# Two-layer transformer trunk: gated FFNs, rotary attention, RMS norms, final norm

A Trainium2 kernel in Tile, and a series of changes to it. Each change is traced through the code, then its result is given.

The kernel runs 256 tokens through two layers, each with a gated FFN, an attention mixer and a second gated FFN, and ends with a final norm. The weights and activations of the products are split into a high and a low `F32R` part, ScalarE making the high part and VectorE the low part, and TensorE multiplies them into the PSUM tags "acc" (5 slots) and "tr" (3 slots). In the down projections `quartered` replaces the plain block products of some pairs of row blocks by seven products of blocks and block sums. In the mixers `Agenda` interleaves projections, head transposes, scores, softmax and value products by a clock that `projections` advances by 0.68 per product. This clock fixes the order of the code, while data dependencies, and the slots of each tag taken in order of first write, order the engines.

## The inputs

The reference program's inputs, by name, type and shape:

~~~text
x: float32 [1, 256, 1024]
ffn1_norm: float32 [2, 1024]
ffn1_w_gate: float32 [2, 1024, 2816]
ffn1_w_up: float32 [2, 1024, 2816]
ffn1_w_down: float32 [2, 2816, 1024]
mix_norm: float32 [2, 1024]
ffn2_norm: float32 [2, 1024]
ffn2_w_gate: float32 [2, 1024, 2816]
ffn2_w_up: float32 [2, 1024, 2816]
ffn2_w_down: float32 [2, 2816, 1024]
a_w_qkv: float32 [1, 1024, 3072]
a_w_o: float32 [1, 1024, 1024]
kv_norm: float32 [1024]
kv_w: float32 [1024, 2048]
b_w_q: float32 [1, 1024, 1024]
b_w_o: float32 [1, 1024, 1024]
final_norm: float32 [1024]
~~~

## The kernel

This version passes the check below. Parts that the changes do not touch are left out, as marked.

~~~python
from contextlib import ExitStack
import numpy as np
import concourse.bass as bass
import concourse.tile as tile
from concourse import mybir
from concourse.masks import make_identity
from concourse._compat import with_exitstack
F32 = mybir.dt.float32
F32R = mybir.dt.float32r
AF = mybir.ActivationFunctionType
ALU = mybir.AluOpType
P = 128
S = 256
NT = S // P
D = 1024
KD = D // P
F = 2816
KF = F // P
H = 16
DH = 64
HG = 4
NG = H // HG
ROT = 16
HALF = ROT // 2
Q = 32
LEAD = 4
EPS = 1e-6
SCALE = DH ** -0.5
BIG = 1e30
GAINS = [("ffn1_norm", 0), ("mix_norm", 0), ("ffn2_norm", 0), ("kv_norm", None),
         ("ffn1_norm", 1), ("mix_norm", 1), ("ffn2_norm", 1)]
LAST_O = ("o", H // 2 - 1)
GX = len(GAINS) * KD
HOMES = ("mk", "gf", "qk", "qk", "pT", "kx6", "kx4", "kx2", "kx0")
# ... lines 35 to 56 left out
def trunk(ctx: ExitStack, tc: tile.TileContext, a: dict, out: bass.AP):
    nc = tc.nc
    PS = bass.MemoryType.PSUM
    const = ctx.enter_context(tc.tile_pool(name="const", bufs=1))
    rawp = ctx.enter_context(tc.tile_pool(name="rawp", bufs=5))
    wp = ctx.enter_context(tc.tile_pool(name="wp", bufs=7))
    xp = ctx.enter_context(tc.tile_pool(name="xp", bufs=1))
    ap_ = ctx.enter_context(tc.tile_pool(name="ap", bufs=22))
    ep = ctx.enter_context(tc.tile_pool(name="ep", bufs=5))
    pp = ctx.enter_context(tc.tile_pool(name="pp", bufs=2))
    sp = ctx.enter_context(tc.tile_pool(name="sp", bufs=4))
    accp = ctx.enter_context(tc.tile_pool(name="accp", bufs=5, space=PS))
    trp = ctx.enter_context(tc.tile_pool(name="trp", bufs=3, space=PS))
    aside = ctx.enter_context(tc.tile_pool(name="aside", bufs=1, space=bass.MemoryType.DRAM))
    def atile(shape, dt=F32, name="a"):
        return ap_.tile(shape, dt, tag="a", name=name)
    def acc(name):
        return accp.tile([P, 512], F32, tag="acc", name=name)
    def flat(ap):
        return ap.rearrange("p c n -> p (c n)")
    def parts_of(hi, lo, src, scale=1.0, later=None):
        def rest():
            if isinstance(scale, float):
                return first, nc.vector.tensor_sub(lo, src, hi.bitcast(F32))
            return first, nc.vector.scalar_tensor_tensor(lo, src, scale, hi.bitcast(F32), op0=ALU.mult, op1=ALU.subtract)
        first = nc.scalar.activation(hi, src, AF.Copy, scale=scale)
        (later or (lambda call: call()))(rest)
    def etile(name, dt=F32):
        return ep.tile([P, S], dt, tag="e", name=name)
    def trt(name):
        return trp.tile([P, 512], F32, tag="tr", name=name)
    both = const.tile([P, GX + KD * S], F32, name="gains_hT")
    gT, hT = both[:, :GX], both[:, GX:].rearrange("p (k s) -> p k s", s=S)
    def load_x(engine, k, end):
        cols = slice(GX + k * S if k else 0, GX + end * S)
        engine.dma_start(both[:, cols], a["gains_xT"][:, cols])
    early = rawp.tile([P, 2, 2, 512], F32, tag="raw", name="raw_0")
# ... lines 94 to 101 left out
    mean = const.tile([P, 1], F32, name="mean")
    nc.vector.memset(mean, 1.0 / D)
    expo = const.tile([P, 1], F32, name="expo")
    nc.vector.memset(expo, -0.5)
    def table(func, after):
        scrap = sp.tile([P, 1], F32, tag="scrap", name="scrap")
        nc.scalar.activation(scrap, after, func, scale=0.0)
    table(AF.Silu, expo)
    ident = const.tile([P, P], F32, name="ident")
    make_identity(nc, ident)
    blocks_mean = const.tile([P, P], F32, name="blocks_mean")
    same = const.tile([P, Q], F32, name="same")
# ... lines 114 to 119 left out
    rot = const.tile([P, NT, 2, ROT], F32, name="rot")
    def load_mask(i):
        mask = xp.tile([P, 3 * P], F32, tag="mk", name=f"mask_{i}")
        nc.sync.dma_start(mask, a["masks"][i])
        return mask
    marks, loads = {}, []
    def queued(p):
        stack = ExitStack()
        for ins in marks.get(p, ()):
            stack.enter_context(tc.issue_after(ins.ins))
        return stack
    def unit(name, k, n, srcs, behind=()):
        raw = rawp.tile([P, k, n], F32, tag="raw", name=f"raw_{name}")
# ... lines 133 to 136 left out
        for j in range(0, k, 1024 // n):
            kk = min(1024 // n, k - j)
            wh = wp.tile([P, kk, n], F32R, tag="wh", name=f"wh_{name}_{j}")
            wl = wp.tile([P, kk, n], F32R, tag="wl", name=f"wl_{name}_{j}")
# ... lines 141 to 147 left out
    def rows(w, k0, k, c0, n):
        return w[k0 * P:(k0 + k) * P, c0:c0 + n].rearrange("(k p) n -> p k n", p=P)
# ... lines 150 to 167 left out
    def gain(k, gi, name, tag="x"):
        if tag == "x":
            if k % 2 == 0:
                twos[name] = xp.tile([P, 2, 2, S], F32R, tag=f"xx{k // 2}", name=f"x_{name}_{k}")
            x = twos[name][:, k % 2]
        else:
            x = xp.tile([P, 2, S], F32R, tag=f"{tag}{k}", name=f"x_{name}_{k}")
# ... lines 175 to 177 left out
    def by_token(xs):
        return [lambda k, t=t: tuple(xs[k][:, i, t * P:(t + 1) * P] for i in range(2)) for t in range(NT)]
    class Norm:
        def __init__(self, gi, name):
            self.gi, self.name, self.x, self.late, self.col, self.row = gi, name, [], [], None, None
        def block(self, k):
            self.scale(k)
            self.square(k)
        def scale(self, k):
            self.x.append(gain(k, self.gi, self.name))
        def square(self, k):
            if k % 2:
                self.two_squares(k - 1)
        def two_squares(self, k):
# ... lines 192 to 197 left out
            if k == KD - 2:
                self.ss = sp.tile([P, S], F32, tag="ss", name=f"ss_{self.name}", bufs=1)
                nc.vector.tensor_add(self.ss, self.two[:, 0], self.two[:, 1])
        def finish(self):
# ... lines 202 to 204 left out
            v = sp.tile([P, NT], F32, tag="var", name=f"v_{self.name}")
            marks[self.name] = [nc.vector.tensor_scalar_add(v, ps[:, :NT], EPS)]
            r = sp.tile([P, NT], F32, tag="rms", name=f"c_{self.name}")
            nc.gpsimd.tensor_tensor(r, v, expo.to_broadcast([P, NT]), op=ALU.pow)
            self.col = [r[:, t:t + 1] for t in range(NT)]
        def fold(self):
            turned = etile(f"t_{self.name}")
            nc.vector.transpose(turned, self.ss)
            self.part = sp.tile([P, S // Q], F32, tag="part", name=f"part_{self.name}")
            nc.vector.tensor_reduce(self.part, turned.rearrange("p (c j) -> p c j", j=Q), axis=mybir.AxisListType.X,
                                    op=ALU.add)
        def gather(self):
            ps = trt(f"row_{self.name}")[:, :S // Q]
            nc.tensor.matmul(ps, blocks_mean, self.part, start=True, stop=True)
            v = sp.tile([P, S // Q], F32, tag="vars", name=f"w_{self.name}")
            marks[self.name] = [nc.vector.tensor_scalar_add(v, ps, EPS)]
            self.root = sp.tile([P, S // Q], F32, tag="root", name=f"d_{self.name}")
            nc.gpsimd.tensor_tensor(self.root, v, expo.to_broadcast([P, S // Q]), op=ALU.pow)
        def total(self):
            def small(n):
                return sp.tile([P, S // Q], F32, tag="small", name=f"{n}_{self.name}", bufs=6)
# ... lines 226 to 234 left out
        def rooted(self):
            self.root = sp.tile([P, S // Q], F32, tag="root", name=f"d_{self.name}")
            nc.gpsimd.tensor_tensor(self.root, self.var, expo.to_broadcast([P, S // Q]), op=ALU.pow)
        def columns(self):
            r = sp.tile([P, NT], F32, tag="rms", name=f"c_{self.name}")
# ... lines 240 to 243 left out
        def no_product(self):
            self.fold()
            self.total()
            self.rooted()
            self.columns()
        def halved(self):
            half = sp.tile([P, NT], F32, tag="half", name=f"h_{self.name}")
            for t in range(NT):
                nc.gpsimd.tensor_scalar(half[:, t:t + 1], self.col[t], 0.5, None, op0=ALU.mult)
            return [half[:, t:t + 1] for t in range(NT)]
        def spread(self):
            self.row = sp.tile([P, S], F32, tag="row", name=f"r_{self.name}", bufs=1)
            nc.vector.transpose(self.row.rearrange("p (c j) -> p c j", j=Q),
                                self.root.rearrange("p (c o) -> p c o", o=1).to_broadcast([P, S // Q, Q]))
        def xs(self):
            return by_token(self.x)
    class Agenda:
        def __init__(self):
            self.now, self.calls = 0.0, []
        def after(self, wait, call, *args):
            self.calls.append((self.now + wait, call, args))
            self.calls.sort(key=lambda c: c[0])
        def soon(self, call):
            self.after(0.7, call)
        def run_next(self):
            at, call, args = self.calls.pop(0)
            self.now = max(self.now, at)
            call(*args)
# ... lines 272 to 279 left out
    class Pieces:
        def __init__(self, specs, beside):
            self.specs, self.raws, self.parts, self.rest, self.behind = specs, [], [], [], None
            self.beside = list(beside)
        def load(self, u):
            while len(self.raws) <= min(u, len(self.specs) - 1):
                name, k, n, srcs = self.specs[len(self.raws)]
                raw = rawp.tile([P, k, n], F32, tag="raw", name=f"raw_{name}")
# ... lines 288 to 292 left out
        def split(self, i):
            end = 2 * len(self.specs)
            while len(self.parts) <= min(i, end - 1):
                m = len(self.parts)
                u, j = divmod(m, 2)
                self.load(u + 2)
                name, k, n, _ = self.specs[u]
                k //= 2
                raw = self.raws[u][:, j * k:j * k + k]
                wh, wl = [wp.tile([P, k, n], F32R, tag=tag, name=f"{tag}_{name}_{j}") for tag in ("wh", "wl")]
                nc.scalar.activation(wh, raw, AF.Copy)
                self.parts.append([(wh[:, r, :], wl[:, r, :]) for r in range(k)])
                self.rest.append(lambda wl=wl, raw=raw, wh=wh: nc.vector.tensor_sub(wl, raw, wh.bitcast(F32)))
                with queued(self.behind):
                    while len(self.rest) > (m < end - 1):
                        self.rest.pop(0)()
        def __getitem__(self, i):
            return self.get(i)
        def get(self, i, lead=LEAD):
            self.split(i + lead)
            return self.parts[i]
    def joined(ac, name, s=None):
        s = etile(f"j_{name}") if s is None else s
        nc.scalar.activation(s, ac[:, S:], AF.Copy)
        nc.vector.tensor_add(s, ac[:, :S], s)
        return s
# ... lines 319 to 327 left out
    def ffn_blocks(name, wg, wu, norm, first=None, beside=(), sums=None, queue=()):
        blocks, pairs, rest = [], {}, []
        def weights(f, n):
            j = 2 * f + 2 * (n == "u")
            return unit(f"{name}_{n}{f}", KD, S, [(None, rows(wu if n == "u" else wg, 0, KD, f * P, S))], queue[j:j + 2])
        def both(f, pair):
            acs = [acc(f"{name}_{n}{f}") for n in "gu"]
            cols = slice(f % 2 * P, (f % 2 + 1) * P)
            products_t(acs, [[(wh[:, cols], wl[:, cols]) for wh, wl in w] for w in pair], norm.x, True, True)
            return acs
        def four(f, pair):
            acs = [(trt if n == "u" and (i or f % 4) else acc)(f"{name}_{n}{f + i}") for n in "gu" for i in range(2)]
            cols = [slice(i * P, (i + 1) * P) for i in range(2)]
            products_t(acs, [[(wh[:, c], wl[:, c]) for wh, wl in w] for w in pair for c in cols], norm.x, True, True)
            return acs
        def close(f, gate, up, g=None, u=None):
            g = joined(gate, f"{name}_g{f}") if g is None else g
            nc.vector.tensor_mul(g, g, norm.row)
            nc.scalar.activation(g, g, AF.Silu)
            u = joined(up, f"{name}_u{f}") if u is None else u
            pair = f // 2
            if sums is not None and pair in sums:
                if f % 2 == 0:
                    pairs[pair] = atile([P, 2, S], name=f"act2_{name}_{f}")
                prod = pairs[pair][:, f % 2]
            else:
                prod = g
            nc.vector.tensor_mul(prod, g, u)
            x = atile([P, 2, S], F32R, name=f"act_{name}_{f}")
            parts_of(x[:, 0], x[:, 1], prod)
            while rest:
                rest.pop(0)()
            if prod is not g and f % 2:
                rest.extend(quarter_sums(pairs.pop(pair), *sums[pair], f"{name}_{f}"))
            blocks.append(x)
            latest.append(x)
# ... lines 364 to 375 left out
        def early_joined(f, acs):
            return (f, *acs, *[joined(ac, f"{name}_{n}{f}", atile([P, 2, S], name=f"j_{name}_{n}{f}")[:, 0])
                               for n, ac in zip("gu", acs)])
        def opening():
            acs = [[(trt if 2 * i + j < 3 else acc)(f"{name}_{n}{i}") for j, n in enumerate("gu")] for i in range(4)]
            parts = []
            def split(raw, k, cols=slice(0, 512), by=2):
                wh, wl = parts[k]
                for i in range(0, 2, by):
                    nc.scalar.activation(wh[:, i:i + by, cols], raw[:, i:i + by, cols], AF.Copy)
                nc.vector.tensor_sub(wl[:, :, cols], raw[:, :, cols], wh[:, :, cols].bitcast(F32))
# ... lines 387 to 392 left out
            for k in range(KD):
                if k % 2 == 0:
                    raws = rawp.tile([P, 2, 2, 512], F32, tag="raw", name=f"raw_{k}") if k else early
                raw = raws[:, k % 2]
                parts.append([wp.tile([P, 2, 512], F32R, tag=tag, name=f"{tag}_0_{k}") for tag in ("wh", "wl")])
# ... lines 398 to 451 left out
    def left_sums(pairs, homes):
        sums, halves = {}, []
        assert len(pairs) <= len(homes)
        for i, home in zip(pairs, homes):
            if home in ("mk", "gf"):
                parts = xp.tile([P, 2, 512], F32R, tag=home, name=f"left_{i}")
                sums[i] = (parts[:, 0], parts[:, 1])
            elif home == "qk":
                if not halves:
                    both = ap_.tile([P, 2, 2, 512], F32R, tag=home, name=f"left_{i}", bufs=2)
                    halves += [both[:, 0], both[:, 1]]
                parts = halves.pop(0)
                sums[i] = (parts[:, 0], parts[:, 1])
            elif home == "pT":
                sums[i] = tuple(pp.tile([P, 512], F32R, tag=home, name=f"left_{i}_{j}") for j in range(2))
            else:
                sums[i] = tuple(xp.tile([P, 512], F32R, tag=f"{home[:2]}{int(home[2]) + j}", name=f"left_{i}_{j}")
                                for j in range(2))
        return sums
    latest = []
    class RightSums:
        def __init__(self, name, w, groups):
            self.kept, self.copies, self.moves = {}, [], []
            rows_of = w.rearrange("(i k p) (c n) -> k c p i n", k=2, p=P, n=512)
            for pairs in groups:
                m, step = len(pairs), max(pairs[-1] - pairs[0], 1)
                home = aside.tile([P, m, 4, 512], F32, tag=f"right_{name}{pairs[0]}", name=f"right_{name}{pairs[0]}")
# ... lines 479 to 482 left out
                self.kept.update({i: home[:, j] for j, i in enumerate(pairs)})
        def copy(self):
            if self.copies:
                with tc.issue_after(loads[-1].ins):
                    nc.sync.dma_start(*self.copies.pop(0))
        def add(self):
            if self.moves:
                to, of = self.moves.pop(0)
                nc.gpsimd.dma_start(to, of, accum_op=ALU.add)
        def paced(self):
            scrap = sp.tile([P, 1], F32, tag="scrap", name="scrap")
            mark = nc.gpsimd.tensor_copy(scrap, latest[-1][:, 0, 0:1].bitcast(F32))
            with tc.issue_after(mark.ins):
                self.add()
    class MadeSums:
        def __init__(self, name, w, pairs):
            home = aside.tile([P, len(pairs), 4, 512], F32, tag=f"made_{name}", name=f"made_{name}")
            self.w, self.name, self.todo, self.ready = w, name, list(enumerate(pairs)), []
            self.home, self.kept = home, {i: home[:, j] for j, i in enumerate(pairs)}
# ... lines 502 to 517 left out
    def made(sums, loads_at, makes_at):
        calls = {}
        for at in loads_at:
            calls.setdefault(at, []).append(sums.load)
        for at in makes_at:
            calls.setdefault(at, []).insert(0, sums.make)
        return {at: lambda run=run: [call() for call in run] for at, run in calls.items()}
    def spaced(copies, adds):
        calls = {}
        for at, sums in copies:
            calls.setdefault(at, []).append(sums.copy)
        for at, sums in adds:
            calls.setdefault(at, []).append(sums.paced)
        return {at: lambda run=run: [call() for call in run] for at, run in calls.items()}
    def together(*tables):
        calls = [dict(enumerate(t)) if not isinstance(t, dict) else t for t in tables]
        def run(f):
            for t in calls:
                if f in t:
                    t[f]()
        return [lambda f=f: run(f) for f in range(KF // 2)]
    def ffn(name, layer, which, norm, after, first=None, beside=(), homes=HOMES, fast=(), queue=(), kept={}, calls={}):
        wg, wu, wd = (a[f"ffn{which}_w_{n}"][layer] for n in ("gate", "up", "down"))
        sums = left_sums(fast, homes)
        blocks = ffn_blocks(name, wg, wu, norm, first, together(beside, calls), sums, queue)
        if which == 1:
            table(AF.Exp, blocks[-1][:, 0, 0:1].bitcast(F32))
        down(f"{name}_d", wd, blocks, sums, kept, norm.halved(), after)
    def quartered(name, w, acts, sums, kept, collected, tail=2):
        blocks = [[tuple(x[:, i, t * P:(t + 1) * P] for i in range(2)) for x in acts] for t in range(NT)]
        c11, c12, m1, m5, m7 = [acc(f"dn_{name}_{n}") for n in ("11", "12", "m1", "m5", "m7")]
        c21, m6, c22 = [trt(f"dn_{name}_{n}") for n in ("21", "m6", "22")]
        begun = set()
        def add(n, ac, x, ws, last=False):
            product([ac], *x, [ws], n not in begun, last)
            begun.add(n)
        def split(n, src):
            k = src.shape[1]
            wh, wl = [wp.tile([P, k, 512], F32R, tag=tag, name=f"{tag}_{name}_{n}") for tag in ("wh", "wl")]
            nc.scalar.activation(wh, src, AF.Copy)
            nc.vector.tensor_sub(wl, src, wh.bitcast(F32))
            return [(wh[:, i, :], wl[:, i, :]) for i in range(k)]
        def load(i):
            raw = rawp.tile([P, 4, 512], F32, tag="raw", name=f"raw_{name}_{i}")
            if i in kept:
                nc.sync.dma_start(raw[:, :2], rows(w, 2 * i, 2, 0, 512))
                nc.sync.dma_start(raw[:, 2], w[(2 * i + 1) * P:(2 * i + 2) * P, 512:])
                right = rawp.tile([P, 4, 512], F32, tag="raw", name=f"raw_{name}_{i}r")
                nc.sync.dma_start(right, kept[i])
                b11, b21 = split(f"{i}a", raw[:, :2])
                b22, = split(f"{i}b", raw[:, 2:3])
                ta, tc = split(f"{i}c", right[:, :2])
                td, tb = split(f"{i}d", right[:, 2:])
                return b11, b21, b22, ta, tc, tb, td
            nc.sync.dma_start(raw.rearrange("p (k c) n -> p k (c n)", k=2), rows(w, 2 * i, 2, 0, D))
            if i not in sums:
                return split(f"{i}a", raw[:, :2]) + split(f"{i}b", raw[:, 2:])
            n = 2 * (sorted(set(sums) - set(kept)).index(i) % 2 if name != "f21_d" else 0)
            ac, bd = [xp.tile([P, 2, 512], F32, tag=f"xx{n + j}", name=f"sum_{name}_{i}{('ac', 'bd')[j]}") for j in range(2)]
            nc.vector.tensor_add(ac, raw[:, 0::3], raw[:, 1:2].to_broadcast([P, 2, 512]))
            nc.vector.tensor_add(bd[:, 0], ac[:, 0], raw[:, 3])
            nc.vector.tensor_add(bd[:, 1], bd[:, 0], raw[:, 2])
            b11, b21 = split(f"{i}a", raw[:, 0::2])
            b22, = split(f"{i}b", raw[:, 3:])
            ta, tc = split(f"{i}c", ac)
            tb, td = split(f"{i}d", bd)
            return b11, b21, b22, ta, tc, tb, td
        def fast(i, ws):
# ... lines 586 to 589 left out
            for n, ac, left, right in (("1", m1, x[0][0], b11), ("11", c11, x[0][1], b21), ("12", c12, l3, b22),
                                       ("5", m5, l5, ta), ("7", m7, l7, tc), ("6", m6, l6, tb),
                                       ("21", c21, x[1][1], td)):
                add(n, ac, left, right, last and len(n) == 1)
        def collect():
            a, b, c, d = [atile([P, 512], name=f"co_{name}_{n}") for n in "abcd"]
# ... lines 596 to 598 left out
            nc.vector.tensor_sub(b, b, m5)
            nc.vector.scalar_tensor_tensor(d, m5, -1.0, c, op0=ALU.mult, op1=ALU.subtract)
            return [[a, b], [c, d]]
        quarters = [[("11", c11), ("12", c12)], [("21", c21), ("22", c22)]]
        pairs = KF // 2
        ahead, held = [load(0)], []
        for i in range(pairs):
# ... lines 606 to 608 left out
            if i in sums:
                fast(i, ws)
                if i == max(sums):
                    collected(collect())
            elif i < pairs - tail:
                for k in range(2):
                    for t in range(NT):
                        for c in range(2):
                            add(*quarters[t][c], blocks[t][2 * i + k], ws[2 * k + c])
            else:
                held += [(2 * i + k, ws[2 * k:2 * k + 2]) for k in range(2)]
        def close(t, c, cols=slice(0, 512), ac=None, between=None):
            n = quarters[t][c][0] if ac is None else "end"
            whole = quarters[t][c][1] if ac is None else ac
            to = whole[:, :cols.stop - cols.start]
            for j, (k, ws) in enumerate(held):
                add(n, to, blocks[t][k], tuple(v[:, cols] for v in ws[c]), k == KF - 1)
                if between is not None and j == len(held) - 2:
                    between()
            return whole
        return close
    def down(name, w, acts, sums, kept, cols, norm):
        outs = []
        def collected(shared):
            for t in range(NT):
                for part in shared[t]:
                    nc.scalar.activation(part, part, AF.Copy, scale=cols[t])
            outs.extend(shared)
        close = quartered(name, w, acts, sums, kept, collected)
        def turn(c, half):
            tr = trt(f"dt_{name}_{c}_{half}")
# ... lines 640 to 646 left out
            for i in range(2):
                norm.block(d + i)
        def turn_first():
            for half in range(2):
                turn(0, half)
        for c in range(2):
            for t in range(NT):
                ac = close(t, c, between=turn_first if (t, c) == (0, 1) else None)
                nc.vector.scalar_tensor_tensor(outs[t][c], ac, cols[t], outs[t][c], op0=ALU.mult, op1=ALU.add)
        norm.late += [lambda half=half: turn(1, half) for half in range(2)]
    def down_last(name, w, acts, sums, kept, h, cols, part, after):
        def collected(shared):
            for t in range(NT):
                for c in range(2):
                    nc.vector.scalar_tensor_tensor(h[t][c], shared[t][c], cols[t], h[t][c], op0=ALU.mult, op1=ALU.add)
        close = quartered(name, w, acts, sums, kept, collected)
        for t in range(NT):
            for c in range(2):
                n = 512 if (t, c) != (1, 1) else S
                ac = close(t, c, slice(0, n))
                nc.vector.scalar_tensor_tensor(h[t][c][:, :n], ac[:, :n], cols[t], h[t][c][:, :n], op0=ALU.mult, op1=ALU.add)
                part(t, slice(c * 512, c * 512 + n))
            if t:
                end = close(1, 1, slice(S, 512), acc(f"dn_{name}_end")[:, :S])
                hc = h[1][1][:, S:]
                nc.vector.scalar_tensor_tensor(hc, end, cols[t], hc, op0=ALU.mult, op1=ALU.add)
                part(t, slice(512 + S, 1024), True)
            after(t)
    def out_t(name, pieces, base, blocks, norm, queue, tail=3):
        accs = [acc(f"ot_{name}_{i}") for i in range(KD // 2)]
        def step(i, k, ws):
            wh, wl = ws
            for j in range(2):
                d = slice((2 * i + j) * P, (2 * i + j + 1) * P)
                ac = accs[i][:, j * S:(j + 1) * S]
                hi, lo = blocks[k][:, 0, :], blocks[k][:, 1, :]
                nc.tensor.matmul(ac, wh[:, d], hi, start=k == 0 and j == 0, stop=False)
                nc.tensor.matmul(ac, wh[:, d], lo, start=False, stop=False)
                nc.tensor.matmul(ac, wl[:, d], hi, start=False, stop=k == KD - 1 and j == 1)
        for k in range(KD - tail):
            with queued(queue.get(k)):
# ... lines 688 to 705 left out
    def rotate(v, t, name):
# ... lines 707 to 709 left out
        ta = sp.tile([P, n, ROT], F32, tag="rota", name=f"ra_{name}", bufs=2)
        tb = sp.tile([P, n, ROT], F32, tag="rotb", name=f"rb_{name}", bufs=2)
# ... lines 712 to 715 left out
    def attention(agenda, operands, mask, name, blocks, idle):
# ... lines 717 to 719 left out
        def scores(pairs):
# ... lines 721 to 735 left out
            for n, (to, (p, i)) in enumerate(zip(ps, heads)):
                nm = sp.tile([P, NT], F32, tag="nm", name=f"nm_{name}{p}_{i}", bufs=8)
                ls = sp.tile([P, NT], F32, tag="ls", name=f"ls_{name}{p}_{i}", bufs=8)
# ... lines 739 to 747 left out
        def soften(sm, nm, ls):
            for t, seg in enumerate(segs):
                nc.scalar.activation(sm[:, seg], sm[:, seg], AF.Exp, bias=nm[:, t:t + 1], scale=-1.0,
                                     accum_out=ls[:, t:t + 1])
            agenda.after(1.3, scale, sm, ls)
# ... lines 753 to 760 left out
        def turned(p, i, n):
            if n == 0:
                trs[p, i] = trt(f"pt_{name}{p}_{i}")
            nc.tensor.transpose(trs[p, i][:, n * P:(n + 1) * P], sms[p, i][:, n * P:(n + 1) * P], ident)
        def turn(p, i, begun=0):
# ... lines 766 to 768 left out
            pT = pTs[p, i] = pp.tile([P, 2, 3 * P], F32R, tag="pT", name=f"pT_{name}{p}_{i}")
            hi = nc.scalar.activation(pT[:, 0], tr, AF.Copy)
            def rest():
                marks[p] = [hi, nc.vector.tensor_sub(pT[:, 1], tr, pT[:, 0].bitcast(F32))]
# ... lines 773 to 799 left out
        def values_on(p):
            values(p, True)
        def close(p, s, acs):
            for own, ac in zip(owns, acs):
                nc.vector.tensor_add(s[own], ac[:DH], s[own])
            x = atile([P, 2, S], F32R, name=f"oT_{name}{p}")
            def split():
                parts_of(x[:, 0], x[:, 1], s, later=lambda low: agenda.soon(lambda: marks.update({("o", p): low()})))
            agenda.soon(split)
            agenda.after(1.5, arrived, x)
        def arrived(x):
            blocks.append(x)
            if len(blocks) == KD:
                table(AF.Silu, x[:, 0, 0:1].bitcast(F32))
        return scores, turn, values, values_on
    def mixer(name, segs, plan, wo, mask, after, queue={}, beside=(), idle={}, far=(), by_kind=False, waits=(9.0, 6.0)):
        n = HG * DH
        blocks, heads, qks, vss = [], {}, {}, {}
        park = aside.tile([Q, 2 * D // Q, NT, P], F32, tag=f"park_{name}", name=f"park_{name}")
# ... lines 819 to 836 left out
        for norm in {id(norm): norm for norm, _, _ in segs}.values():
            for i in range(len(norm.late)):
                agenda.after(1.5 + 0.5 * i, lambda norm=norm: norm.late.pop(0)())
            if norm.col is None:
                agenda.after(8.7 if norm is segs[0][0] else 14.0, column, norm)
        scores, turn, values, values_on = attention(agenda, lambda g: (qks[g], vss.get(g)), mask, name, blocks, idle)
        def turns(p):
            for i in range(2):
                turn(p, i)
        def turn_in(g, t):
            if t == 0:
                qks[g] = ap_.tile([P, 2, 4, NT, P], F32R, tag="qk", name=f"qk_{name}{g}", bufs=2)
            tr = trt(f"qt_{name}{g}_{t}")
            for i, kind in enumerate("qk"):
                s = heads[kind, g, t].rearrange("p a b -> p (a b)")
                for k in range(2):
                    at = (2 * i + k) * P
                    nc.tensor.transpose(tr[:, at:at + P], s[:, k * P:(k + 1) * P], ident)
            parts_of(*[qks[g][:, i, :, t, :] for i in range(2)], tr.rearrange("p (k n) -> p k n", n=P), later=agenda.soon)
            if t == NT - 1:
                for wait, step, p in plan[g]:
                    agenda.after(wait, {"s": scores, "t": turns, "v": values, "vt": values_on}[step], p)
        def block_of(kind, g):
            k = "qk".index(kind)
            return P // DH * HG * (k * NG + g if by_kind else 2 * g + k)
        def sent(t, rt, spans):
            tt = atile([P, rt.shape[-1]], name=f"tt_{name}{spans[0][1]}_{t}")
            nc.vector.transpose(tt, rt)
            def store():
                for at, block, c in spans:
                    for q in range(P // Q):
                        own = slice(q * Q, (q + 1) * Q)
                        nc.sync.dma_start(park[:, block:block + c // Q, t, own],
                                          tt[own, at:at + c].rearrange("i (n j) -> i n j", j=Q))
            agenda.after(1.5, store)
        def fetch(g):
            raws = []
            for kind in "qk":
                raw = atile([P, 2, NT * P], name=f"qkT_{name}{kind}{g}")
                first = block_of(kind, g)
                for q in range(P // Q):
                    nc.sync.dma_start(raw[q * Q:(q + 1) * Q],
                                      park[:, first + q:first + P // DH * HG:P // Q].rearrange("i b t n -> i b (t n)"))
                raws.append(raw)
            agenda.after(waits[1], divide, g, raws)
        def divide(g, raws):
            qks[g] = ap_.tile([P, 2, 4, NT, P], F32R, tag="qk", name=f"qk_{name}{g}", bufs=2)
            for i, raw in enumerate(raws):
                parts_of(*[flat(qks[g][:, h, 2 * i:2 * i + 2].rearrange("p b t n -> p b (t n)")) for h in range(2)],
                         flat(raw), later=agenda.soon)
            for wait, step, p in plan[g]:
                agenda.after(wait, {"s": scores, "t": turns, "v": values, "vt": values_on}[step], p)
        def evacuate(i, t, r, ac, parts):
            at, turned, spans = 0, [], []
            wide = sum(c for kind, _, _, c, _ in parts if kind != "v")
            if wide:
                rt = atile([P, wide // DH, DH], name=f"rt_{name}{i}_{t}")
                nc.scalar.activation(flat(rt), ac[:, :wide], AF.Copy, scale=r)
                agenda.soon(lambda: rotate(rt, t, f"{name}{i}_{t}"))
            for kind, _, _, c, first in parts:
                for j in range(c // n):
                    src = ac[:, at:at + n]
                    if kind == "v":
                        v = atile([P, HG, 2, DH], F32R, name=f"vs_{name}{first + j}_{t}")
                        vss.setdefault(first + j, []).append(v)
                        parts_of(v[:, :, 0], v[:, :, 1], src.rearrange("p (j d) -> p j d", d=DH), r, later=agenda.soon)
                    else:
                        heads[kind, first + j, t] = rt[:, at // DH:at // DH + HG]
                        if first + j in far:
                            block = block_of(kind, first + j)
                            if spans and spans[-1][1] + spans[-1][2] // Q == block:
                                spans[-1][2] += n
                            else:
                                spans.append([at, block, n])
                        turned.append(first + j)
                    at += n
            if spans:
                agenda.after(1.6, sent, t, flat(rt), spans)
            for g in sorted(set(turned)):
                if ("q", g, t) in heads and ("k", g, t) in heads:
                    if g not in far:
                        agenda.after(4.4 - 0.8 * t if i == 0 else 3.2, turn_in, g, t)
                    elif t == NT - 1:
                        agenda.after(waits[0], fetch, g)
        def projections():
            for i, (norm, x, parts) in enumerate(segs):
                acs = [acc(f"{''.join(part[0] for part in parts)}_{name}{i}_{t}") for t in range(NT)]
                for k0 in range(0, KD, 4):
                    for t in range(NT):
                        for k in range(k0, k0 + 4):
                            w = pieces[4 * i + k // 2][k % 2]
                            product([acs[t]], *x[t](k), [w], k == 0, k == KD - 1)
                            yield 0.68
                        if k0 + 4 == KD:
                            agenda.after(0.6 if norm.col is None else 0.0,
                                         lambda t=t, i=i, norm=norm, ac=acs[t], parts=parts:
                                         evacuate(i, t, norm.col[t], ac, parts))
        agenda.run(projections())
        agenda.run(out_t(f"{name}o", pieces, base, blocks, after, queue))
    def first(k):
        if k % 2 == 0:
            load_x(nc.sync, k, k + 2 if k else 1)
        n0.scale(k)
    n0, n1, n2 = Norm(0, "n0"), Norm(1, "n1"), Norm(2, "n2")
    n3, n5, n6 = Norm(4, "n3"), Norm(5, "n5"), Norm(6, "n6")
    f10, f20, f11, f21 = [RightSums(name, w, groups) for name, w, groups in (
        ("f10_d", a["ffn1_w_down"][0], ((1, 3), (5, 7))),
        ("f20_d", a["ffn2_w_down"][0], ((2, 4), (6, 8))),
        ("f11_d", a["ffn1_w_down"][1], ((1, 3), (5, 7))),
        ("f21_d", a["ffn2_w_down"][1], ((1, 2), (4, 5), (7, 8))))]
    calls_f10 = spaced([(at, f10) for at in (2, 2, 3, 3, 4, 4, 5, 5)], [(at, f10) for at in (3, 4, 5, 6, 7, 8, 9, 9)])
    ffn("f10", 0, 1, n0, n1, first, fast=(1, 2, 3, 4, 5, 6, 7), kept=f10.kept, calls=calls_f10)
    nc.sync.dma_start(rot, a["rot"].rearrange("t p c n -> p t c n"))
    mask = load_mask(0)
    xs = n1.xs()
    w, n = a["a_w_qkv"][0], HG * DH
    qk = [(n1, xs, [("q", w, g * n, n, g), ("k", w, H * DH + g * n, n, g)]) for g in range(NG)]
    v = [(n1, xs, [("v", w, 2 * H * DH + g * n, 2 * n, g)]) for g in (0, 2)]
    def steps(g, first, *at):
        return [(first, "s", (2 * g, 2 * g + 1))] + [(wait, step, 2 * g + i)
                                                     for wait, step, i in zip(at, "tvtv", (0, 0, 1, 1))]
    def joined_steps(g, first, *at):
        return [(first, "s", (2 * g, 2 * g + 1))] + [(wait, step, 2 * g + i)
                                                     for wait, step, i in zip(at, ("t", "vt", "v"), (0, 0, 1))]
    def ending(at, apart=2.6):
        return [(at, "t", 4)] + [(at + apart * i + 2.1, "vt" if i < 3 else "v", 4 + i) for i in range(4)]
    mixer("a", [qk[0], v[0], qk[1], qk[2], qk[3], v[1]],
          [steps(0, 3.0, 11.0, 14.5, 16.5, 19.3), steps(1, 3.0, 11.0, 13.8, 16.5, 19.3), steps(2, 3.0),
           [(4.0, "s", (6, 7))] + ending(8.4)],
          a["a_w_o"][0], mask, n2, {3: 4, 4: 5}, beside=[lambda: None] * 2 + [f20.copy] * 12, idle={4: [f20.add] * 2, 8: [f20.add], 12: [f20.add], 16: [f20.add] * 3}, far=(0, 1, 2))
    calls_f20 = spaced([(at, f11) for at in range(4, 8)], [(1, f20)] + [(at, f11) for at in range(6, 10)])
    m20 = MadeSums("f20_d", a["ffn2_w_down"][0], (0, 3, 7))
    ffn("f20", 0, 2, n2, n3, fast=tuple(range(9)), queue=(6, 7) + (LAST_O,) * 6, kept=m20.kept | f20.kept,
        calls=calls_f20, beside=together(made(m20, (0, 1, 2), (1, 2, 3))))
    kx = []
    calls_f11 = spaced([(at, f11) for at in range(1, 5)], [(at, f11) for at in range(2, 10, 2)])
    ffn("f11", 1, 1, n3, n5, homes=HOMES[:5]+("qk","qk"), fast=(1, 2, 3, 4, 5, 6, 7),
        beside=[lambda k=k: kx.append(gain(k, 3, "kx", "kx")) for k in range(KD)], kept=f11.kept, calls=calls_f11)
    mask = load_mask(1)
    xkv, xq = by_token(kx), n5.xs()
    wq, wkv = a["b_w_q"][0], a["kv_w"]
    kv = [(n3, xkv, [("k", wkv, g * n, n, g), ("v", wkv, H * DH + g * n, n, g)]) for g in range(2)]
    q = [(n5, xq, [("q", wq, g * n, 2 * n, g)]) for g in (0, 2)]
    k2, v2 = [(n3, xkv, [(kind, wkv, c0 + 2 * n, 2 * n, 2)]) for kind, c0 in (("k", 0), ("v", H * DH))]
    mixer("b", [kv[0], q[0], kv[1], k2, q[1], v2],
          [joined_steps(0, 3.0, 11.0, 15.5, 19.8), joined_steps(1, 4.0, 12.4, 16.5, 20.7), [],
           steps(2, 2.2) + [(7.0, "s", (6, 7))] + ending(9.4, 2.7)],
          a["b_w_o"][0], mask, n6, {3: 4}, beside=[lambda: None] * 2 + [f21.copy] * 12, idle={4: [f21.add], 8: [f21.add] * 2, 16: [f21.add] * 3}, far=(0, 1), by_kind=True)
    m21 = MadeSums("f21_d", a["ffn2_w_down"][1], (0, 3))
    calls_f21 = spaced([], [(at, f21) for at in range(1, 7)])
    sums = left_sums(range(9), ("mk", "kx4", "kx6", "qk", "qk", "pT", "qk", "qk", "gf"))
    h = [[xp.tile([P, 512], F32, tag=f"kx{2 * t + c}", name=f"h_{t}_{c}") for c in range(2)] for t in range(NT)]
    turned = aside.tile([Q, KD, P // Q, 2 * P], F32, tag="turned", name="turned")
    squares_of = []
    def turn_squares(m):
        part = atile([P, 2 * S], name=f"turned_{m}")
        nc.vector.transpose(part, flat(hT[:, 2 * m:2 * m + 2, :]))
        squares_of.append(part)
    def set_aside(m):
        for r in range(P // Q):
            nc.sync.dma_start(turned[:, 2 * m:2 * m + 2, r],
                              squares_of[m][r * Q:(r + 1) * Q].rearrange("i (k n) -> i k n", k=2))
    def gather_h(t, c):
        for b in range(P // Q):
            at = t * P + b * Q
            nc.sync.dma_start(h[t][c][b * Q:(b + 1) * Q].rearrange("i (n j) -> i n j", j=Q),
                              turned[:, 4 * c:4 * c + 4, :, at:at + Q].rearrange("i k a j -> i (k a) j"))
    turns = {}
    for i in range(4):
        turns.setdefault(1 + i // 2, []).append(lambda i=i: turn_squares(i))
        turns.setdefault(4 + i // 2, []).append(lambda i=i: set_aside(i))
        turns.setdefault(6 + i // 2, []).append(lambda i=i: gather_h(i // 2, i % 2))
    turns = {at: lambda run=run: [call() for call in run] for at, run in turns.items()}
    blocks = ffn_blocks("f21", a["ffn2_w_gate"][1], a["ffn2_w_up"][1], n6, beside=together(turns, calls_f21, made(m21, (0, 1), (1, 2))), sums=sums,
                        queue=(4, 5, 6, 7) + (LAST_O,) * 4)
    parts = [[], []]
    outs = [[None, None] for t in range(NT)]
    squared = []
    def finish_part(t, cols, last=False):
        n = cols.stop - cols.start
        part = sp.tile([P, 1], F32, tag="ssqf", name=f"ssq_{t}_{cols.start}", bufs=5)
        junk = atile([P, 512], name=f"sq_{t}_{cols.start}")[:, :n]
        c, o = divmod(cols.start, 512)
        src = h[t][c][:, o:o + n]
        if last:
            nc.vector.tensor_tensor_reduce(junk, src, src, scale=1.0 / D, scalar=total(t), op0=ALU.mult, op1=ALU.add,
                                           accum_out=part)
        else:
            squared.append(nc.scalar.activation(junk, src, AF.Square, scale=D ** -0.5, accum_out=part))
        parts[t].append(part)
        if o == 0:
            outs[t][c] = atile([P, 512], name=f"out_{t}_{c}")
        nc.vector.tensor_mul(outs[t][c][:, o:o + n], src, gfin[:, cols])
    def total(t):
        v = sp.tile([P, 1], F32, tag="varf", name=f"var_{t}")
        nc.gpsimd.tensor_scalar(v, parts[t][0], parts[t][1], EPS, op0=ALU.add, op1=ALU.add)
        return v
    def finish(t):
        v = parts[t][-1] if t else total(t)
        r = sp.tile([P, 1], F32, tag="rmsf", name=f"rms_{t}")
        nc.gpsimd.tensor_tensor(r, v, expo, op=ALU.pow)
        roots.append(r)
    roots = []
    def store_first():
        with tc.issue_after(squared[-1].ins):
            for c in range(2):
                nc.scalar.activation(outs[0][c], outs[0][c], AF.Copy, scale=roots[0])
                nc.sync.dma_start(out[0, :P, c * 512:(c + 1) * 512], outs[0][c])
# ... lines 1045 to 1052 left out
    gfin = xp.tile([P, D], F32, tag="xx2", name="gfin")
# ... lines 1054 to 1057 left out
_INS = ["ffn1_w_gate", "ffn1_w_up", "ffn1_w_down", "ffn2_w_gate", "ffn2_w_up", "ffn2_w_down",
        "a_w_qkv", "a_w_o", "kv_w", "b_w_q", "b_w_o", "final_norm"]
def kernel(**inputs):
# ... lines 1061 to 1070 left out
    for name, v in [(n, inputs[n]) for n in _INS] + [("gains_xT", gains_xT), ("rot", rot), ("masks", masks)]:
        v = np.ascontiguousarray(v)
        arrays[f"in_{name}_dram"] = v
        args[name] = nc.dram_tensor(f"in_{name}_dram", v.shape, mybir.dt.from_np(v.dtype), kind="ExternalInput").ap()
    out = nc.dram_tensor("out_0_dram", (1, S, D), F32, kind="ExternalOutput").ap()
# ... lines 1076 to 1080 left out
~~~

## The check

Each version is built for the chip and then run in the instruction-level simulator with its race detector on. The run must end, and the outputs must be finite and agree with the reference within bounds. A version can fail by a data race (a PSUM bank conflict among them), a semaphore race, a deadlock, NaN or inf, wrong values, a read of memory that it has not written, or a refusal by the build. The simulator fills memory that was never written with NaN and refuses most reads of bytes that still belong to an earlier tile. Tile gives a tile its slot at its first write; tiles of one tag take their slots in the order in which the code first writes them, while other ready work may be reordered; a deadlock over slots is found when the kernel is built.

## Change 1, to the kernel above

~~~diff
--- before.py
+++ after.py
@@ -902,22 +902,11 @@
                         parts_of(v[:, :, 0], v[:, :, 1], src.rearrange("p (j d) -> p j d", d=DH), r, later=agenda.soon)
                     else:
                         heads[kind, first + j, t] = rt[:, at // DH:at // DH + HG]
-                        if first + j in far:
-                            block = block_of(kind, first + j)
-                            if spans and spans[-1][1] + spans[-1][2] // Q == block:
-                                spans[-1][2] += n
-                            else:
-                                spans.append([at, block, n])
                         turned.append(first + j)
                     at += n
-            if spans:
-                agenda.after(1.6, sent, t, flat(rt), spans)
             for g in sorted(set(turned)):
                 if ("q", g, t) in heads and ("k", g, t) in heads:
-                    if g not in far:
-                        agenda.after(4.4 - 0.8 * t if i == 0 else 3.2, turn_in, g, t)
-                    elif t == NT - 1:
-                        agenda.after(waits[0], fetch, g)
+                    agenda.after(4.4 - 0.8 * t if i == 0 else 3.2, turn_in, g, t)
         def projections():
             for i, (norm, x, parts) in enumerate(segs):
                 acs = [acc(f"{''.join(part[0] for part in parts)}_{name}{i}_{t}") for t in range(NT)]
@@ -963,7 +952,7 @@
     mixer("a", [qk[0], v[0], qk[1], qk[2], qk[3], v[1]],
           [steps(0, 3.0, 11.0, 14.5, 16.5, 19.3), steps(1, 3.0, 11.0, 13.8, 16.5, 19.3), steps(2, 3.0),
            [(4.0, "s", (6, 7))] + ending(8.4)],
-          a["a_w_o"][0], mask, n2, {3: 4, 4: 5}, beside=[lambda: None] * 2 + [f20.copy] * 12, idle={4: [f20.add] * 2, 8: [f20.add], 12: [f20.add], 16: [f20.add] * 3}, far=(0, 1, 2))
+          a["a_w_o"][0], mask, n2, {3: 4, 4: 5}, beside=[lambda: None] * 2 + [f20.copy] * 12, idle={4: [f20.add] * 2, 8: [f20.add], 12: [f20.add], 16: [f20.add] * 3})
     calls_f20 = spaced([(at, f11) for at in range(4, 8)], [(1, f20)] + [(at, f11) for at in range(6, 10)])
     m20 = MadeSums("f20_d", a["ffn2_w_down"][0], (0, 3, 7))
     ffn("f20", 0, 2, n2, n3, fast=tuple(range(9)), queue=(6, 7) + (LAST_O,) * 6, kept=m20.kept | f20.kept,
~~~

The change removes the `park` route from `evacuate`, so every group of both mixers reaches `qks` through `turn_in`, and mixer "a" no longer passes `far`. Two things are to be checked: whether each `rt` held in `heads` is rotated and keeps its slot of tag "a" until `turn_in` reads it, and whether each "qk" tile is first written only after `scores` has read the tile two before it.

`evacuate` writes `rt` and queues `rotate` through `agenda.soon`, 0.7 later. It queues `turn_in` with a wait of at least 3.2, so the rotation is coded before `nc.tensor.transpose` reads the view in `heads`. A slot is released after its last reader, which is that transpose. A segment is 16 products of 0.68, or 10.88. The longest holds are in mixer "b", where q and k of a group come one segment apart: two segments of `rt`, four tiles, stay live out of `bufs=22`. The `tt` and `raw` tiles of the removed route no longer take slots of "a".

In mixer "a" the groups complete in segments 0, 2, 3 and 4, so `turn_in` is due to write `qks` first at 13.16, 33.12, 44.0 and 54.88. `scores` is due on `qks[0]` at 17.48 and on `qks[1]` at 38.84. In mixer "b" the first writes are due at 22.24, 33.12, 54.88 and 54.88, the reads at 27.96 and 39.84. Each reader precedes the writer two tiles later by at least 15, more than slips of one 0.68 step per call can close. Both "qk" slots get freed in order. The plan steps of the groups do not cross either: in "a" the steps "t" 0, "v" 1, "t" 2, "v" 3 and "t" 4 are due at 25.48, 33.78, 46.84, 55.14 and 66.0, and in "b" at 35.96, 44.76, 48.24, 56.54 and 67.0, so the "pT" tiles are made and read in pair order.

Verdict: it passes the check.

Result: the version passed the check.

## Change 2, to the kernel above

~~~diff
--- before.py
+++ after.py
@@ -981,7 +981,7 @@
     mixer("b", [kv[0], q[0], kv[1], k2, q[1], v2],
           [joined_steps(0, 3.0, 11.0, 15.5, 19.8), joined_steps(1, 4.0, 12.4, 16.5, 20.7), [],
            steps(2, 2.2) + [(7.0, "s", (6, 7))] + ending(9.4, 2.7)],
-          a["b_w_o"][0], mask, n6, {3: 4}, beside=[lambda: None] * 2 + [f21.copy] * 12, idle={4: [f21.add], 8: [f21.add] * 2, 16: [f21.add] * 3}, far=(0, 1), by_kind=True)
+          a["b_w_o"][0], mask, n6, {3: 4}, beside=[lambda: None] * 2 + [f21.copy] * 12, idle={4: [f21.add], 8: [f21.add] * 2, 16: [f21.add] * 3}, far=(), by_kind=True)
     m21 = MadeSums("f21_d", a["ffn2_w_down"][1], (0, 3))
     calls_f21 = spaced([], [(at, f21) for at in range(1, 7)])
     sums = left_sums(range(9), ("mk", "kx4", "kx6", "qk", "qk", "pT", "qk", "qk", "gf"))
~~~

The change empties `far` for mixer "b", so groups 0 and 1 are transposed by `turn_in` instead of going through `park`, `fetch` and `divide`. Two things are to be checked: whether `qks[0]` and `qks[1]` are complete before `scores` reads them and free their "qk" slots for later groups, and whether the earlier plan steps keep the "pT" tiles and `blocks` in pair order.

A segment takes 16 × 0.68 = 10.88. Group 0 has its k in segment 0 and its q in segment 1, so `turn_in` is due at 22.24 and 24.96. Each call writes the high half at once and queues the low half 0.7 later. The plan starts from the call with `t == NT - 1`, so `scores` is due at 27.96, after both halves of both `t`. Group 1 follows at 33.12 and 35.84, with `scores` at 39.84. `qks[2]` and `qks[3]` are first written at 54.88, when both readers of the two "qk" slots are already coded.

Group 0 then has "t" 0 at 35.96, "vt" 0 at 40.46 and "v" 1 at 44.76. Group 1 has "t" 2 at 48.24, "vt" 2 at 52.34 and "v" 3 at 56.54, and `ending` starts at 67.0. Pair 1 has no "t" of its own, so "vt" 0 turns it. The "pT" tiles are thus made for pairs 0, 1, 2, 3, 4 in order, and pair 1 is read before pair 2 is turned, pair 3 before pair 4. The value steps ascend, and `close` queues `arrived` with one constant wait of 1.5, so `blocks` keeps pair order.

Verdict: it passes the check.

Result: the version passed the check.

## Change 3, on top of change 2

~~~diff
--- before.py
+++ after.py
@@ -664,7 +664,7 @@
             for c in range(2):
                 n = 512 if (t, c) != (1, 1) else S
                 ac = close(t, c, slice(0, n))
-                nc.vector.scalar_tensor_tensor(h[t][c][:, :n], ac[:, :n], cols[t], h[t][c][:, :n], op0=ALU.mult, op1=ALU.add)
+                nc.vector.scalar_tensor_tensor(h[t][c], ac, cols[t], h[t][c], op0=ALU.mult, op1=ALU.add)
                 part(t, slice(c * 512, c * 512 + n))
             if t:
                 end = close(1, 1, slice(S, 512), acc(f"dn_{name}_end")[:, :S])
~~~

The change makes the accumulating `scalar_tensor_tensor` in `down_last` cover all 512 columns of `h[t][c]` and `ac` instead of the first `n`. Two things are to be checked: whether columns `S:` of the `c22` tile returned by `close(1, 1, slice(0, S))` have been written when they are read, and whether `h[1][1][:, S:]` receives each contribution exactly once, counting the later `end`.

In "f21_d" `sums` covers `range(9)`, `pairs` is 22 // 2 = 11 and `tail` is 2. Pairs 0 to 8 go to `fast` and pairs 9 and 10 to `held`, so the `elif i < pairs - tail` branch never runs. The loop in `fast` adds to `m1`, `c11`, `c12`, `m5`, `m7`, `m6` and `c21`, never to `c22`. The first write of `c22` is therefore `close(1, 1, slice(0, S))`, where `to = whole[:, :cols.stop - cols.start]` is 256 columns wide. `close` returns `whole`, and the changed line reads all 512. Columns 256 to 511 lie in a "tr" slot that earlier served an up accumulator of `four`, made by `trt`. These bytes still belong to that tile, and the simulator refuses the read.

`h[1][1][:, S:]` gets its shared part in `collected` and its held part from `end`, added through `hc`. The changed line adds `cols[1]` times the leftover in between, a second fault. The refused read comes first, being an operand of that addition. A chip is harmed too: the Trainium skill's PSUM page says bytes a matmul does not write keep their old data, readable by VectorE.

Verdict: it reads memory that it has not written, or goes out of bounds.

Result: the version read memory that it had not written, or went out of bounds.

~~~text
RuntimeError: Attempt to read data for psum tensor dn_f21_d_22_10168 (id: 345) accessed memory that's potentially conflicting with
  - f21_u19_9923 (line 87, id: 333)
~~~
